# A change to a kernel

A Trainium2 kernel in Tile. Each change is traced through the code before it is run; then its result is given, and at the end why.

## The inputs

From the reference program:

~~~python
D_MODEL = 1024
BATCH = 1
SEQ = 256
DEPTH = 2
HEAD_DIM = 64
GDN_WIDTH = 3 * D_MODEL // 8
CONV_WIDTH = D_MODEL // 4
FOX_WIDTH = D_MODEL - GDN_WIDTH - CONV_WIDTH
MIX_WIDTH = GDN_WIDTH + CONV_WIDTH + FOX_WIDTH
GDN_HEADS = GDN_WIDTH // HEAD_DIM
FOX_HEADS = FOX_WIDTH // HEAD_DIM
GDN_SHORT_CONV = 4
GDN_CHUNK = 64
CONV_KERNEL = 31
FOX_BLOCK = 128
FFN_DENSE = ((8 * D_MODEL // 3 + 127) // 128) * 128
N_EXPERTS = 8
TOP_K = 2
FFN_EXPERT = 7 * D_MODEL // 2
MOE_BLOCK = 128
N_DENSE = (DEPTH + 1) // 2
N_MOE = DEPTH // 2
DEEPNORM_ALPHA = (2 * DEPTH) ** 0.25
DEEPNORM_BETA = (8 * DEPTH) ** -0.25
LN_EPS = 1e-5
NORM_EPS = 1e-6
IN_SIZES = (GDN_WIDTH, GDN_WIDTH, GDN_WIDTH, GDN_HEADS, GDN_HEADS, GDN_WIDTH,
            2 * CONV_WIDTH,
            FOX_WIDTH, FOX_WIDTH, FOX_WIDTH, FOX_HEADS)
IN_COLS = sum(IN_SIZES)
CHUNK = 64
WINDOW = 128
WIN_CHUNKS = WINDOW // CHUNK
BAND = (WIN_CHUNKS + 1) * CHUNK
ATTN_WIDTH = D_MODEL // 2
LRU_WIDTH = D_MODEL
def setup_inputs(seed=0):
    out = dict(first_inputs(seed))
    for name, value in second_inputs(seed + 1).items():
        if name != "x":
            out[name + "_2"] = value
    return out
def setup_inputs(seed=0):
    import zlib
    import numpy as np
    out = dict(_drawn_inputs(seed))
    spreads = {}
    factors = {'gdn_norm_w': 3.478,
     'cnv_dw_b': 3.565,
     'cnv_ln_g': 3.551,
     'cnv_ln_b': 7.442,
     'gate_bias_2': 3.543,
     'attn_sinks_2': 23.894,
     'lru_ba_2': 8.0,
     'lru_bx_2': 4.388,
     'mem_norm_2': 8.0,
     'conv_b_2': 2.873,
     'ffn2_norm_2': 4.315}
    for name, (base, spread) in spreads.items():
        noise = np.random.default_rng([zlib.crc32(name.encode()), seed]).standard_normal(out[name].shape)
        drawn = base * np.exp(spread * noise) if base else spread * noise
        out[name] = jnp.asarray(drawn.astype(out[name].dtype))
    for name, factor in factors.items():
        out[name] = (out[name] * factor).astype(out[name].dtype)
    return out
~~~

## The kernel

This version passes the check below. Parts that the changes do not touch are left out, as marked.

~~~python
import math
from contextlib import ExitStack
import numpy as np
import concourse.bass as bass
import concourse.tile as tile
from concourse import mybir
F32 = mybir.dt.float32
F32R = mybir.dt.float32r
BF16 = mybir.dt.bfloat16
I32 = mybir.dt.int32
AF = mybir.ActivationFunctionType
ALU = mybir.AluOpType
AX = mybir.AxisListType
PSUM = bass.MemoryType.PSUM
T = 256
D = 1024
KD = 8
FF = 2816
KF = 22
FE = 3584
NE = 8
ALPHA = 4.0 ** 0.25
CH = 2048
NEG = -1.0e30
LEVELS = (16, 32)
# ... lines 26 to 28 left out
    same = (j // 64) == (c // 64)
# ... lines 30 to 73 left out
C_OFF, C_ARR = _consts()
C_N = C_OFF["mL"][0]
C_F = (C_ARR.shape[1] - C_N) // 128
MASKS = ("mL", "mA", "mC") + tuple(f"M{b}" for b in LEVELS) + tuple(f"M_same{b}" for b in LEVELS + (64,))
def _cols(v):
    return np.ascontiguousarray(np.asarray(v).reshape(-1, 128).T)
# ... lines 80 to 88 left out
        cols[f"cdw{l}"] = g("cnv_dw_w")[l].reshape(31, 2, 128).transpose(2, 1, 0).reshape(128, 62)
        for n in ("cnv_dw_b", "cnv_ln_g", "cnv_ln_b", "ln_mix_g", "ln_mix_b", "ln_ffn_g", "ln_ffn_b"):
            cols[f"{n}{l}"] = _cols(g(n)[l])
        z6 = np.zeros(6, np.float32)
        rows[f"sbias{l}"] = np.concatenate([g("gdn_dt_bias")[l], z6, g("fox_f_bias")[l]])
        rows[f"alog{l}"] = np.concatenate([g("gdn_a_log")[l], z6, z6])
        for n in ("ffn1_norm", "mix_norm", "gate_bias", "conv_b", "lru_ba", "lru_bx", "lru_lambda",
                  "mem_norm", "ffn2_norm"):
            cols[f"{n}_2{l}"] = _cols(g(n + "_2")[l])
        cols[f"cw2{l}"] = g("conv_w_2")[l].reshape(4, 8, 128).transpose(2, 1, 0).reshape(128, 32)
        rows[f"sinks{l}"] = g("attn_sinks_2")[l]
    cols["final_norm"] = _cols(g("final_norm_2"))
    rows["sgn"] = np.concatenate([np.ones(6), -np.ones(12)]).astype(np.float32)
    return cols, rows
def _pack(d, axis):
    offs, arrs, o = {}, [], 0
    for k, v in d.items():
        n = v.shape[-1]
        offs[k] = (o, n)
        arrs.append(v)
        o += n
    return offs, np.ascontiguousarray(np.concatenate(arrs, axis))
_SHAPES = {
    'mix_scale': (2, 1024), 'gdn_conv_w': (2, 4, 1152), 'gdn_a_log': (2, 6), 'gdn_dt_bias': (2, 6),
    'gdn_norm_w': (2, 64), 'cnv_dw_w': (2, 31, 256), 'cnv_dw_b': (2, 256), 'cnv_ln_g': (2, 256),
    'cnv_ln_b': (2, 256), 'fox_f_bias': (2, 6), 'ln_mix_g': (2, 1024), 'ln_mix_b': (2, 1024),
    'ln_ffn_g': (2, 1024), 'ln_ffn_b': (2, 1024), 'ffn1_norm_2': (2, 1024), 'mix_norm_2': (2, 1024),
    'gate_bias_2': (2, 3072), 'attn_sinks_2': (2, 8), 'conv_w_2': (2, 4, 1024), 'conv_b_2': (2, 1024),
    'lru_ba_2': (2, 1024), 'lru_bx_2': (2, 1024), 'lru_lambda_2': (2, 1024), 'mem_norm_2': (2, 1024),
    'ffn2_norm_2': (2, 1024), 'final_norm_2': (1024,),
}
_z = {k: np.zeros(s, np.float32) for k, s in _SHAPES.items()}
_c, _r = _params(_z)
P_OFF, _pa = _pack(_c, 1)
R_OFF, _ra = _pack(_r, 0)
P_N, R_N = _pa.shape[1], _ra.shape[0]
SMALL = {
    'x': (128, KD, T), 'mem': (128, KD, T), 'cst': C_ARR.shape, 'pc': (128, P_N), 'pr': (1, R_N),
    'wrt': (128, KD, NE), 'lru': (2, 2, 128, 8, 64),
}
STREAM = {
    's1': 2 * D * 3218 + 2 * D * D + 3 * D * FF,
    'sm': NE * 3 * D * FE,
    's2': 2 * (D * 6400 + 512 * D + D * D + 512 * D + D * D + D * D + 6 * D * FF),
}
RAW = 4
NG2 = 12
CS = 1024
FIRST = 768
NHL = 4
NU = {'br': 32, 'm': 16, 'w': 18}
PSB = {'mm': 3, 'sm': 2, 'fx': 2, 'st': 1}
QPERM = [0, 4, 1, 5, 2, 6, 3, 7]
class K:
    def __init__(self, tc, nc, a, ctx):
        self.tc, self.nc, self.a, self.ctx = tc, nc, a, ctx
        self.log = {s: [] for s in STREAM}
        self.pos = {s: 0 for s in STREAM}
        self.cur = None
        ep = lambda **kw: ctx.enter_context(tc.tile_pool(**kw))
        self.base = ep(name="base", bufs=1)
        self.wp = ep(name="wp", bufs=1)
        self.pm = ep(name="pm", bufs=1, space=PSUM)
        self.ph = None
    def act(self, out, in_, func, bias=0.0, scale=1.0, **kw):
        if func == AF.Copy:
            return self.nc.scalar.activation(out, in_, func, scale=scale, **kw)
        return self.nc.scalar.activation(out, in_, func, bias=bias, scale=scale, **kw)
    def tt(self, out, a, b, op):
        return self.nc.vector.tensor_tensor(out=out, in0=a, in1=b, op=op)
    def ts(self, out, a, s1, op0, s2=None, op1=None):
        if op1 is None:
            return self.nc.vector.tensor_scalar(out=out, in0=a, scalar1=s1, scalar2=None, op0=op0)
        return self.nc.vector.tensor_scalar(out=out, in0=a, scalar1=s1, scalar2=s2, op0=op0, op1=op1)
    def stt(self, out, a, s, b, op0, op1):
        return self.nc.vector.scalar_tensor_tensor(out=out, in0=a, scalar=s, in1=b, op0=op0, op1=op1)
    def mm(self, out, l, r, start, stop, **kw):
        return self.nc.tensor.matmul(out, lhsT=l, rhs=r, start=start, stop=stop, skip_group_check=True, **kw)
    def mm3(self, out, lp, rp, start, stop):
        (lh, ll), (rh, rl) = lp, rp
        self.mm(out, lh, rh, start, False)
        self.mm(out, lh, rl, False, False)
        self.mm(out, ll, rh, False, stop)
    def tr(self, out, in_):
        n = in_.shape[0]
        return self.nc.tensor.transpose(out, in_, self.c("ident")[:n, :n])
    def split(self, h, l, src, scale=None):
        if scale is None:
            self.act(h, src, AF.Copy)
            self.tt(l, src, h.bitcast(F32), ALU.subtract)
        else:
            self.act(h, src, AF.Copy, scale=scale)
            self.stt(l, src, scale, h.bitcast(F32), ALU.mult, ALU.subtract)
    def c(self, n):
        o, w = C_OFF[n]
        return self.cst[:, o:o + w]
    def p(self, n, i=None):
        o, w = P_OFF[n]
        return self.pc[:, o:o + w] if i is None else self.pc[:, o + i:o + i + 1]
    def r(self, n):
        o, w = R_OFF[n]
        return self.pr[:, o:o + w]
    def setup(self):
        nc, a = self.nc, self.a
        self.pc = self.base.tile([128, P_N], F32, name="pc")
        self.pr = self.base.tile([128, R_N], F32, name="pr")
        self.cst = self.base.tile([128, C_N], F32, name="cst")
        self.wrt = self.base.tile([128, KD, NE], F32, name="wrt")
        self.ready = False
    def setup2(self):
        if self.ready:
            return
        self.ready = True
        nc, a = self.nc, self.a
        nc.scalar.dma_start(out=self.pc, in_=a['pc'])
        nc.scalar.dma_start(out=self.cst, in_=a['cst'][:, :C_N])
        nc.scalar.dma_start(out=self.pr, in_=a['pr'].to_broadcast([128, R_N]))
        f = self.base.tile([128, C_F, 128], F32, name="mk", tag="xz", bufs=2)
        nc.scalar.dma_start(out=f.rearrange("p a b -> p (a b)"), in_=a['cst'][:, C_N:])
        nc.scalar.dma_start(out=self.wrt, in_=a['wrt'])
        self.fmask = f
    def setup3(self):
        if self.ready == 2:
            return
        self.setup2()
        self.ready = 2
        nc, f = self.nc, self.fmask
        self.identb = self.base.tile([128, 128], BF16, name="identb")
        nc.vector.tensor_copy(out=self.identb, in_=self.c("ident"))
        t = self.base.tile([128, len(MASKS), 128], BF16, name="mkb")
        nc.gpsimd.tensor_copy(out=t, in_=f[:, :len(MASKS)])
        self.masks = {n: t[:, i] for i, n in enumerate(MASKS)}
        sel = self.base.tile([128, 512], F32R, name="selt")
        self.act(sel, f[:, len(MASKS):].rearrange("p a b -> p (a b)"), AF.Copy)
        self.selc = sel[:, :18]
        self.selq = sel[:, 128:].rearrange("p (i c) -> p i c", i=3)
        w = lambda n, m: self.base.tile([128, m], F32, name=n)
        self.negA, self.cdw, self.gnm = [], [], []
        self.hb = {n: [] for n in ("lru_ba", "lru_bx", "gate_bias")}
        lam, e, t = w("lam", 2 * KD), w("lspe", 2 * KD), w("lsp", 2 * KD)
        for l in range(2):
            nc.vector.tensor_copy(out=lam[:, l * KD:l * KD + KD], in_=self.p(f"lru_lambda_2{l}"))
        self.act(e, lam, AF.Abs)
        self.act(e, e, AF.Exp, scale=-1.0)
        self.act(e, e, AF.Ln, bias=self.c("one"))
        self.ts(t, lam, -1.0, ALU.mult, 0.0, ALU.max)
        self.tt(t, t, e, ALU.add)
        self.ts(t, t, -4.0, ALU.mult)
        self.lsp = [t[:, l * KD:l * KD + KD] for l in range(2)]
        for l in range(2):
            t = w(f"negA{l}", 18)
            self.act(t, self.r(f"alog{l}"), AF.Exp)
            self.negA.append(t)
            t = w(f"cdwh{l}", 62)
            self.ts(t, self.p(f"cdw{l}"), 0.5, ALU.mult)
            self.cdw.append(t)
            t = w(f"gnm{l}", 3)
            self.ts(t, self.p(f"mix_scale{l}")[:, 0:3], self.p(f"gnw{l}"), ALU.mult)
            self.gnm.append(t)
            for n in self.hb:
                t = w(f"{n}{l}", P_OFF[f"{n}_2{l}"][1])
                self.ts(t, self.p(f"{n}_2{l}"), 0.5, ALU.mult)
                self.hb[n].append(t)
    def run_pieces(self, st, pieces, pre=None):
        i = 0
        while i < len(pieces):
            n, j = 0, i
            while j < len(pieces) and n + pieces[j][4] <= (FIRST if pre and not i else CH):
                n += pieces[j][4]
                j += 1
            raw = self.load_chunk(st, pieces[i:j], n) if i or not pre else pre
            o = 0
            while i < j:
                w, m = 0, i
                while m < j and w + pieces[m][4] <= CS:
                    w += pieces[m][4]
                    m += 1
                hi = self.wp.tile([128, CS], F32R, name="hi", tag="hi", bufs=NHL)
                lo = self.wp.tile([128, CS], F32R, name="lo", tag="lo", bufs=NHL)
                self.act(hi[:, :w], raw[:, o:o + w], AF.Copy)
                self.tt(lo[:, :w], raw[:, o:o + w], hi[:, :w].bitcast(F32), ALU.subtract)
                o += w
                w = 0
                for q in pieces[i:m]:
                    yield q, (hi[:, w:w + q[4]], lo[:, w:w + q[4]])
                    w += q[4]
                i = m
    def raw(self):
        return self.wp.tile([128, CH], F32, name="raw", tag="raw", bufs=RAW)
    def load_chunk(self, st, pieces, n):
        off = self.pos[st]
        self.pos[st] += 128 * n
        self.log[st].append((tuple(pieces), off, n))
        raw = self.raw()
        src = self.a[st][off:off + 128 * n].rearrange("(p n) -> p n", p=128)
        self.nc.sync.dma_start(out=raw[:, :n], in_=src)
        return raw
    def bank(self, tag="mm", shape=(2, 256), dt=F32):
        return self.pm.tile([128] + list(shape), dt, name="ps_" + tag, tag=tag, bufs=PSB[tag])
    def sb(self, shape, name, dt=F32, bufs=1):
        return self.ph.tile([128] + list(shape), dt, name=name, tag=name, bufs=bufs)
    def projS(self, st, groups, K_, rhs, evict, korder=None, hook=None, pre=None):
        order = korder or list(range(K_))
        pieces = [(n, ix, k * 128, c0, 128) for g in groups for k in order for (n, ix, c0) in g]
        it = self.run_pieces(st, pieces, pre)
        i0 = 0
        for g in groups:
            banks = [self.bank() for _ in range((len(g) + 1) // 2)]
            for n, k in enumerate(order):
                rp = rhs(k)
                for j in range(len(g)):
                    _, lp = next(it)
                    self.mm3(banks[j // 2][:, j % 2], lp, rp, start=(n == 0 and (j % 2 == 0)), stop=(n == K_ - 1))
            if hook:
                hook()
            for j in range(0, len(g), 2):
                n = min(2, len(g) - j)
                evict(i0 + j, n, banks[j // 2][:, :n])
            i0 += len(g)
    def projM(self, st, name, idx, col0, w, K_, lhs, evict):
        pieces = [(name, idx, k * 128, col0, w) for k in range(K_)]
        it = self.run_pieces(st, pieces)
        banks = [self.bank(shape=(512,)) for _ in range(2)]
        for k in range(K_):
            lh, ll = lhs(k)
            _, rp = next(it)
            for t in range(2):
                s = slice(t * 128, t * 128 + 128)
                self.mm3(banks[t][:, :w], (lh[:, s], ll[:, s]), rp, start=(k == 0), stop=(k == K_ - 1))
        for t in range(2):
            evict(t, banks[t][:, :w])
    def stats(self, n, mean):
        st = self.bank("st", shape=(2, 2))
        keep = {}
        def mms(c, src, start, stop):
            for t in range(2):
                self.mm(st[:, t, c:c + 1], src[:, t * 128:t * 128 + 128], self.c("one"), start=start and t == 0, stop=stop)
        def add(c, z):
            last = c == n - 1
            if mean:
                if c == 0:
                    keep['z'] = z
# ... lines 331 to 333 left out
                else:
                    acc = keep.get('za')
                    if acc is None:
                        acc = keep['za'] = self.base.tile([128, T], F32, name="sz", tag="sz", bufs=1)
                    self.tt(acc, keep['z'], z, ALU.add)
                    keep['z'] = acc
            if c == 0:
                keep['q'] = self.base.tile([128, T], F32, name="sq", tag="sq", bufs=1)
# ... lines 342 to 351 left out
    def rstd(self, var, name):
        o = self.small([2], name + "_r")
        self.nc.gpsimd.tensor_tensor(out=o, in0=var, in1=self.c("mhalf"), op=ALU.pow)
        return o
    def small(self, shape, name, dt=F32, bufs=2):
        return self.base.tile([128] + list(shape), dt, name=name, tag=name, bufs=bufs)
    def ln_finish(self, st, n, eps):
# ... lines 359 to 368 left out
        for i, col in enumerate((r, mr)):
            for t in range(2):
                self.mm(b[:, i, t * 128:t * 128 + 128], col[:, t:t + 1].to_broadcast([128, 128]), self.c("ident"),
                        start=(i == 0 and t == 0), stop=True)
        return b
    def rms_finish(self, st, n=D):
        v = self.small([2], "rms_v")
        self.ts(v, st[:, :2, 1], 1.0 / n, ALU.mult, 1e-6, ALU.add)
        r = self.rstd(v, "rms")
        b = self.bank("sm", shape=(T,))
        for t in range(2):
            self.mm(b[:, t * 128:t * 128 + 128], r[:, t:t + 1].to_broadcast([128, 128]), self.c("ident"),
                    start=(t == 0), stop=True)
        R = self.small([T], "R", bufs=2)
        self.act(R, b, AF.Copy)
        return R, r
    def new_x(self, name):
        return self.base.tile([128, KD, T], F32, name=name, tag="xz", bufs=2)
    def new_hl(self):
        h = self.base.tile([128, KD, T], F32R, name="xh", tag="xh", bufs=1)
        l = self.base.tile([128, KD, T], F32R, name="xl", tag="xl", bufs=1)
        return h, l
    def tmp(self, name="tmp", shape=(T,), dt=F32):
        return self.base.tile([128] + list(shape), dt, name=name, tag="tmp", bufs=8)
    def xhl(self, k):
        return self.xh[:, k], self.xl[:, k]
    def phase(self):
        return self.tc.tile_pool(name="phase", bufs=1)
    def ffn(self, st, n1, n3, n2, idx, evict, R=None):
        h = self.ph.tile([128, KF, T], F32R, name="ffh", tag="ffh", bufs=1)
        l = self.ph.tile([128, KF, T], F32R, name="ffl", tag="ffl", bufs=1)
        def ev(i, n, ps):
            f = i // 2
            if R is not None:
                ab = self.sb([2, T], "ffab", bufs=3)
                self.tt(ab, ps, R[:, None, :].to_broadcast([128, 2, T]), ALU.mult)
            else:
                ab = ps
            s = self.tmp("ffs")
            self.act(s, ab[:, 0], AF.Silu)
            self.tt(s, s, ab[:, 1], ALU.mult)
            self.split(h[:, f], l[:, f], s)
        g0 = PSB['mm']
        fs = [list(range(g0))] + [[f] for f in range(g0, KF)]
        groups = [[(n, idx, f * 128) for f in g for n in (n1, n3)] for g in fs]
        self.projS(st, groups, KD, self.xhl, ev)
        groups = [[(n2, idx, 0), (n2, idx, 128)]] + [[(n2, idx, c * 128)] for c in range(2, KD)]
        self.projS(st, groups, KF, lambda k: (h[:, k], l[:, k]), evict)
    def resid_ln(self):
        z = self.new_x("z")
        st, add = self.stats(KD, True)
        x = self.x
        def ev(c0, n, ps):
            for i in range(n):
                c = c0 + i
                self.stt(z[:, c], x[:, c], ALPHA, ps[:, i], ALU.mult, ALU.add)
                add(c, z[:, c])
        return z, st, ev
    def ln_apply(self, z, b, gname, bname, hl=True, gain=None):
        x = self.new_x("x")
        h, l = self.new_hl() if hl else (None, None)
        st, add = self.stats(KD, False) if gain else (None, None)
        for c in range(KD):
            t1 = self.tmp()
            self.tt(t1, z[:, c], b[:, 0], ALU.mult)
            self.tt(t1, t1, b[:, 1], ALU.add)
            self.act(x[:, c], t1, AF.Identity, bias=self.p(bname, c), scale=self.p(gname, c))
            if gain:
                add(c, x[:, c])
            if hl:
                self.split(h[:, c], l[:, c], x[:, c], self.p(gain, c) if gain else None)
        self.x, self.xh, self.xl = x, h, l
        return st
    def ffn_block1(self, l):
        with self.phase() as self.ph:
            z, st, ev = self.resid_ln()
            self.ffn('s1', 'ffn_w1', 'ffn_w3', 'ffn_w2', l, ev)
            b = self.ln_finish(st, D, 1e-5)
            self.ln_apply(z, b, f"ln_ffn_g{l}", f"ln_ffn_b{l}")
    def resid_rms(self, scale, gain):
        z = self.new_x("z")
        st, add = self.stats(KD, False)
        x = self.x
        h, l = self.new_hl() if gain else (None, None)
        def ev(c0, n, ps):
            for i in range(n):
                c = c0 + i
                self.stt(z[:, c], ps[:, i], scale, x[:, c], ALU.mult, ALU.add)
                add(c, z[:, c])
                if gain:
                    self.split(h[:, c], l[:, c], z[:, c], self.p(gain, c))
        return z, st, h, l, ev
    def softmax_T(self, segs, sink=None, scale=1.0):
        ns = len(segs)
        m = self.small([2], "fmx", bufs=4)
        sm = self.small([2], "fsum", bufs=4)
        pp = self.ph.tile([128, 2, T], F32, name="fp", tag="fp", bufs=2)
        for j, (s, n) in enumerate(segs):
            self.nc.vector.tensor_reduce(out=m[:, j:j + 1], in_=s, axis=AX.X, op=ALU.max, negate=sink is None)
        if sink is not None:
            self.ts(m[:, :ns], m[:, :ns], sink, ALU.max, -1.0, ALU.mult)
        elif scale != 1.0:
            self.ts(m[:, :ns], m[:, :ns], scale, ALU.mult)
        for j, (s, n) in enumerate(segs):
            self.act(pp[:, j, :n], s, AF.Exp, bias=m[:, j:j + 1], scale=scale, accum_out=sm[:, j:j + 1])
        if sink is not None:
            es = self.small([2], "fes", bufs=4)
            self.act(es[:, :ns], m[:, :ns], AF.Exp, bias=sink)
            self.tt(sm[:, :ns], sm[:, :ns], es[:, :ns], ALU.add)
        self.nc.vector.reciprocal(sm[:, :ns], sm[:, :ns])
        pt = self.bank("fx", shape=(4, 128))
        i = 0
        for j, (s, n) in enumerate(segs):
            self.ts(pp[:, j, :n], pp[:, j, :n], sm[:, j:j + 1], ALU.mult)
            for kt in range(n // 128):
                self.tr(pt[:, i], pp[:, j, kt * 128:kt * 128 + 128])
                i += 1
        sT = self.ph.tile([128, 4, 128], F32, name="fpT", tag="fpT", bufs=3)
        self.act(sT[:, :i], pt[:, :i], AF.Copy)
        out, i = [], 0
        for s, n in segs:
            out.append(sT[:, i:i + n // 128])
            i += n // 128
        return out
    def mixer1(self, l, first=False):
        with self.phase() as self.ph:
            self._mixer1(l, first)
    def _mixer1(self, l, first):
        nc = self.nc
        x = self.x
        W = 'w_in'
        n0 = dict(q=0, k=384, v=768, gate=1164, ga=1548, gb=1804, fq=2060, fk=2444, fv=2828)
        cols = lambda n, m: [(W, l, n0[n] + i * 128) for i in range(m)]
        qkv = [self.g2("qkv") for _ in range(3)]
        fb = self.new_x("fb")
        gl, fq, fk = fb[:, 0:2], fb[:, 2:5], fb[:, 5:8]
        uu = self.sb([2, T], "uu")
        fv = self.sb([2, 384], "fv")
        G = self.sb([5, T], "G")
        def ev_qkv(i0, n, ps):
            for j in range(n):
                i = i0 + j
                if i < 2:
                    self.act(gl[:, i], ps[:, j], AF.Tanh, scale=0.5)
                    continue
                i -= 2
                acc = self.tmp("cacc")
                self.act(acc, ps[:, j], AF.Copy, scale=self.p(f"gcw{l}", i * 4 + 3))
                for s in (1, 2, 3):
                    self.stt(acc[:, s:], ps[:, j, :T - s], self.p(f"gcw{l}", i * 4 + 3 - s), acc[:, s:], ALU.mult, ALU.add)
                self.act(qkv[i // 3][:, i % 3], acc, AF.Silu)
        cl = cols('gb', 2) + cols('q', 9)
        pre = None
        if first:
            pre = self.load_chunk('s1', [(n, ix, 0, c0, 128) for (n, ix, c0) in cl[:6]], FIRST)
            self.load_rest()
            self.split_x()
        self.projS('s1', [cl[:6], cl[6:8], cl[8:10], cl[10:]], KD, self.xhl, ev_qkv, hook=self.setup2, pre=pre)
        self.setup3()
        a1 = self.small([2, 18], "a1", bufs=1)
        bc = lambda r: r[:, None, :].to_broadcast([128, 2, 18])
        def ev_v(t, ps):
            self.act(fv[:, t], ps[:, :384], AF.Copy)
            self.tt(a1[:, t], ps[:, 384:402], self.r(f"sbias{l}"), ALU.add)
        self.projM('s1', 'w_in_v', l, 0, 402, KD, self.xhl, ev_v)
        self.tt(a1, a1, bc(self.r("sgn")), ALU.mult)
        e1 = self.small([2, 18], "e1", bufs=1)
        self.act(e1, a1, AF.Abs)
        self.act(e1, e1, AF.Exp, scale=-1.0)
        self.act(e1, e1, AF.Ln, bias=self.c("one"))
        self.stt(a1, a1, 0.0, e1, ALU.max, ALU.add)
        val = self.small([2, 18], "val", bufs=1)
        self.stt(val, a1, -1.0, bc(self.negA[l]), ALU.mult, ALU.mult)
        g, lnb, logf = val[:, :, 0:6], val[:, :, 6:12], val[:, :, 12:18]
        oS = self.gdn(l, qkv, g, lnb)
        def ev_rest(i0, n, ps):
            for j in range(n):
                i = i0 + j
                if i < 2:
                    self.stt(uu[:, i], gl[:, i], 1.0, ps[:, j], ALU.add, ALU.mult)
                elif i < 5:
                    self.act(fq[:, i - 2], ps[:, j], AF.Copy, scale=0.125)
                elif i < 8:
                    self.act(fk[:, i - 5], ps[:, j], AF.Copy)
                else:
                    self.act(G[:, i - 8], ps[:, j], AF.Copy)
        cl = cols('ga', 2) + cols('fq', 3) + cols('fk', 3) + cols('gate', 3)
        self.projS('s1', [cl[i:i + 2] for i in range(0, 11, 2)], KD, self.xhl, ev_rest)
        mh, ml = self.new_hl()
        self.fox(l, fq, fk, fv, logf, mh, ml)
        self.conv_branch(l, uu, G)
        self.act(G, G, AF.Silu)
        for i in range(2):
            self.split(mh[:, 3 + i], ml[:, 3 + i], G[:, 3 + i], self.p(f"mix_scale{l}", 3 + i))
        self.gdn_out(l, oS, G, mh, ml)
        z, st, ev = self.resid_ln()
        order = [5, 6, 7, 3, 4, 0, 1, 2]
        groups = [[('w_out', l, c * 128) for c in range(0, 6)]] + [[('w_out', l, c * 128)] for c in range(6, 8)]
        self.projS('s1', groups, KD, lambda k: (mh[:, k], ml[:, k]), ev, korder=order)
        b = self.ln_finish(st, D, 1e-5)
        self.ln_apply(z, b, f"ln_mix_g{l}", f"ln_mix_b{l}")
    def g1(self, name):
        return self.ph.tile([128, 3, 128], F32, name=name, tag="g1", bufs=6)
    def g2(self, name, shape=(3, T)):
        return self.ph.tile([128] + list(shape), F32, name=name, tag="g2", bufs=NG2)
    def rows_r(self, src, ps_rows):
        n = src.shape[2]
        rx = self.ph.tile([128, 2, 128], F32, name="rx", tag="rx", bufs=1)
        self.nc.gpsimd.memset(rx, 0.0)
        hi = rx[:, :, 0:n]
        hr = self.small([2, 12], "rxh", F32R, bufs=1)
        self.act(hr[:, :, :n], src, AF.Copy)
        self.nc.vector.tensor_copy(out=hi, in_=hr[:, :, :n].bitcast(F32))
        self.tt(rx[:, :, 32:32 + n], src, hi, ALU.subtract)
        for t in range(2):
            self.tr(ps_rows[:, t], rx[:, t])
    def gdn(self, l, qkv, g, lnb):
        nc = self.nc
        q, k, v = qkv
        H = lambda i, par: 2 * i + par
        ss = self.bank("sm", shape=(2, 12))
        for i in range(6):
            sq = self.tmp("zq")
            self.act(sq, qkv[i // 3][:, i % 3], AF.Square)
            for t in range(2):
                self.mm(ss[:, t, 2 * i:2 * i + 2], sq[:, t * 128:t * 128 + 128], self.c("hsel"),
                        start=(i == 0 and t == 0), stop=True)
        lr = self.small([2, 12], "lr", bufs=1)
        self.act(lr, ss, AF.Ln, bias=self.c("eps6"))
        self.ts(lr, lr, -0.5, ALU.mult)
        gcp = self.bank("sm", shape=(2, 12))
        for t in range(2):
            self.mm(gcp[:, t, 0:6], self.c("U64"), g[:, t], start=(t == 0), stop=True)
            self.mm(gcp[:, t, 6:12], self.c("B64"), g[:, t], start=False, stop=True)
        rv = self.small([2, 12], "rv", bufs=1)
        cb, rA = rv[:, :, 0:6], rv[:, :, 6:12]
        self.tt(cb, lr[:, :, 6:12], gcp[:, :, 0:6], ALU.subtract)
        self.stt(rA, lr[:, :, 0:6], -math.log(8.0), gcp[:, :, 0:6], ALU.add, ALU.add)
        rL = self.small([2, 6], "rL", bufs=1)
        self.tt(rL, lr[:, :, 6:12], gcp[:, :, 0:6], ALU.add)
        self.tt(rL, rL, lnb, ALU.add)
        ex = self.small([2, 18], "ex", bufs=1)
        self.tt(ex[:, :, 6:12], cb, gcp[:, :, 6:12], ALU.add)
        rp = self.bank("sm", shape=(2, 128))
        self.rows_r(rv, rp)
        rows = self.ph.tile([128, T], F32R, name="rows", tag="rows", bufs=1)
        self.act(rows, rp.rearrange("p t c -> p (t c)"), AF.Copy)
        def decay(kind, mask, bias):
            out = [self.g2(f"dec{t}", (2, 3, 128)) for t in range(2)]
            for i in range(3):
                pd = self.bank("sm", shape=(2, 2, 128))
                self.mm(pd.rearrange("p a t c -> p (a t) c"), self.identb,
                        self.masks[mask][:, None, :].to_broadcast([128, 4, 128]), start=True, stop=False)
                for par in range(2):
                    hh = kind * 6 + H(i, par)
                    self.mm(pd[:, par].rearrange("p t c -> p (t c)"), self.selc[:, hh:hh + 1].to_broadcast([128, 128]),
                            rows, start=False, stop=True)
                for t in range(2):
                    for par in range(2):
                        self.act(out[t][:, par, i], pd[:, par, t], AF.Exp, bias=bias[:, t, H(i, par):H(i, par) + 1])
            return out
        def gram(dec, other):
            for t in range(2):
                s = slice(t * 128, t * 128 + 128)
                for par in range(2):
                    hp = slice(par * 64, par * 64 + 64)
                    pg = self.bank("sm", shape=(3, 128))
                    for i in range(3):
                        self.mm(pg[:, i], k[hp, i, s], other[hp, i, s], start=True, stop=True)
                    self.tt(dec[t][:, par], pg, dec[t][:, par], ALU.mult)
            return dec
        L = gram(decay(0, "mL", rL), k)
        six = lambda a: a.rearrange("p a i c -> p (a i) c")
        mk = lambda n: self.masks[n][:, None, :].to_broadcast([128, 6, 128])
        d16 = self.c("d16")[:, None, :].to_broadcast([128, 12, 16])
        At = [self.g2("A", (6, 128)) for _ in range(2)]
        dl = self.ph.tile([128, 12, 16], F32, name="dl", tag="dl", bufs=1)
        for t in range(2):
            self.tt(At[t], six(L[t]), mk("M_same16"), ALU.mult)
            nc.vector.tensor_reduce(out=dl[:, 6 * t:6 * t + 6], in_=At[t].rearrange("p m (r j) -> p m j r", j=16), axis=AX.X,
                                    op=ALU.add)
        self.tt(dl, d16, dl, ALU.subtract)
        xt = self.ph.tile([128, 12, 16], F32, name="xt16", tag="xt16", bufs=1)
        nc.vector.tensor_copy(out=xt, in_=d16)
        prod = self.ph.tile([128, 12 * 16], F32, name="xpr", tag="xpr", bufs=1)
        for i0 in range(0, 16, 2):
            dd = self.ph.tile([128, 2, 192], F32, name="dd", tag="dd", bufs=2)
            nc.gpsimd.tensor_tensor(out=dd, in0=dl.rearrange("p m j -> p (m j)")[:, None].to_broadcast([128, 2, 192]),
                                    in1=self.c("d16")[:, i0:i0 + 2, None].to_broadcast([128, 2, 192]), op=ALU.mult)
            pb = self.bank("sm", shape=(2, 12, 16))
            self.mm(pb.rearrange("p a m j -> p (a m j)"), self.c("B16"), dd.rearrange("p a n -> p (a n)"), start=True, stop=True)
# ... lines 660 to 666 left out
        X = [self.g2("X", (6, 128)) for _ in range(2)]
        XT = [self.g2("XT", (6, 128)) for _ in range(2)]
        def expand(t, n, b):
            r = 128 // b
            self.tt(XT[t].rearrange("p m (r j) -> p m r j", r=r), n[:, :, None, :].to_broadcast([128, 6, r, b]),
                    self.masks[f"M_same{b}"].rearrange("p (r j) -> p r j", r=r)[:, None].to_broadcast([128, 6, r, b]),
                    ALU.mult)
        for b in LEVELS:
            for t in range(2):
                A = At[t]
                nc.gpsimd.tensor_tensor(out=A, in0=six(L[t]), in1=mk(f"M{b}"), op=ALU.mult)
                if b == 16:
                    expand(t, xc[t], b)
# ... lines 680 to 692 left out
                n = self.ph.tile([128, 6, 2 * b], F32, name="xc", tag=f"xc{b}", bufs=2)
# ... lines 694 to 702 left out
        vb = self.g2("vb", (2, 6, 64))
        b64 = lambda s: s[:, :, None].to_broadcast([128, 6, 64])
        for t in range(2):
            pt = self.bank("sm", shape=(3, 128))
# ... lines 707 to 724 left out
        for i in range(3):
            for t in range(2):
                for par in range(2):
                    self.mm(pe[par * 64:par * 64 + 64, i, 2 * t:2 * t + 2],
                            g[:, t, H(i, par):H(i, par) + 1].to_broadcast([128, 64]), self.c("hsel"),
                            start=(i == 0 and t == 0), stop=True)
        eg = self.small([3, 4], "eg", bufs=1)
# ... lines 732 to 748 left out
        S = [None]
# ... lines 750 to 786 left out
    def gdn_out(self, l, oS, G, mh, ml):
        v = self.g2("gv")
        for i in range(3):
            sq = self.tmp("zq")
            self.act(sq, oS[:, i], AF.Square)
            pr = self.bank("sm", shape=(T,))
            self.mm(pr, self.c("B64"), sq, start=True, stop=True)
            self.ts(v[:, i], pr, 1.0 / 64, ALU.mult, 1e-6, ALU.add)
        self.act(v, v, AF.Sqrt)
        self.nc.vector.reciprocal(v, v)
# ... lines 797 to 818 left out
    def fox(self, l, fq, fk, fv, logf, mh, ml):
        pc = self.bank("fx", shape=(2, 6))
        self.mm(pc[:, 0], self.c("triU"), logf[:, 0], start=True, stop=True)
        self.mm(pc[:, 1], self.c("one").to_broadcast([128, 128]), logf[:, 0], start=False, stop=False)
        self.mm(pc[:, 1], self.c("triU"), logf[:, 1], start=False, stop=True)
        cc = self.small([2, 6], "fcc", bufs=1)
        self.act(cc, pc, AF.Copy)
        pr = self.bank("fx", shape=(2, 128))
        self.rows_r(cc, pr)
        cr = self.ph.tile([128, T], F32R, name="cr", tag="cr", bufs=1)
        self.act(cr, pr.rearrange("p t c -> p (t c)"), AF.Copy)
        for i in range(3):
            PT = []
            for par in range(2):
# ... lines 833 to 836 left out
                for t, a, n in ((0, 0, 128), (1, 256, 256)):
                    qt = slice(t * 128, t * 128 + 128)
                    self.mm(ps[:, a:a + T], self.selc[:, 12 + h:13 + h].to_broadcast([128, 128]), cr, start=(t == 0),
                            stop=False)
                    self.mm(ps[:, a:a + T], cr[:, qt], self.selc[:, h:h + 1].to_broadcast([128, T]), start=False,
                            stop=False)
                    self.mm(ps[:, a + n - 128:a + n], self.identb, self.masks["mC"], start=False, stop=False)
# ... lines 844 to 854 left out
    def moe(self, l):
        with self.phase() as self.ph:
            return self._moe(l)
    def _top1(self, lg, name):
        m = self.small([2], name + "m")
        self.nc.vector.tensor_reduce(out=m, in_=lg, axis=AX.X, op=ALU.max)
        bc = lambda z: z[:, :, None].to_broadcast([128, 2, NE])
        i8 = self.c("iota8")[:, None, :].to_broadcast([128, 2, NE])
        cand = self.small([2, NE], name + "c")
        self.tt(cand, lg, bc(m), ALU.is_equal)
# ... lines 865 to 870 left out
    def _moe(self, l):
# ... lines 872 to 874 left out
        for t in range(2):
            for k in range(KD):
                self.mm(lgp[:, t], x[:, k, t * 128:t * 128 + 128], self.wrt[:, k], start=(k == 0 and t == 0),
                        stop=(k == KD - 1))
        lg = self.small([2, NE], "lg")
# ... lines 880 to 890 left out
        self.tt(ge, ge, gr, ALU.mult)
        bc = lambda z: z[:, :, None].to_broadcast([128, 2, NE])
        gate = self.small([2, NE], "gatee")
        self.tt(gate, o1, bc(gr), ALU.mult)
# ... lines 895 to 900 left out
        self.mm(rp[:, 0], self.c("triS"), sel[:, 0], start=True, stop=True)
        self.mm(rp[:, 1], self.c("one").to_broadcast([128, 128]), sel[:, 0], start=False, stop=False)
        self.mm(rp[:, 1], self.c("triS"), sel[:, 1], start=False, stop=True)
        self.mm(rp[:, 2], self.c("one").to_broadcast([128, 128]), sel[:, 0], start=False, stop=False)
        self.mm(rp[:, 2], self.c("one").to_broadcast([128, 128]), sel[:, 1], start=False, stop=True)
        rank = self.small([2, NE], "rank")
        self.stt(rank, rp[:, 0:2], 1.0, sel, ALU.add, ALU.mult)
# ... lines 908 to 912 left out
        xth = self.base.tile([128, 2, KD, 128], F32R, name="xth", tag="xh", bufs=1)
        xtl = self.base.tile([128, 2, KD, 128], F32R, name="xtl", tag="xl", bufs=1)
# ... lines 915 to 939 left out
    def _experts(self, xth, xtl, rank, gate, acc, tile_):
        nc = self.nc
        NB = FE // 512
# ... lines 943 to 947 left out
        def prep(e0):
            oh = self.ph.tile([128, 2, 2, 128], F32R, name="oh", tag="oh", bufs=2)
# ... lines 950 to 952 left out
            h = self.ph.tile([128, KD, 2, 128], F32R, name="xgh", tag="xgh", bufs=2)
            lo = self.ph.tile([128, KD, 2, 128], F32R, name="xgl", tag="xgl", bufs=2)
# ... lines 955 to 962 left out
            oht = self.ph.tile([128, 2, 2, 128], F32R, name="oht", tag="oht", bufs=2)
# ... lines 964 to 977 left out
        def up(e, fb):
# ... lines 979 to 986 left out
            s = self.ph.tile([128, 4, 128], F32, name="es", tag="es", bufs=2)
# ... lines 988 to 991 left out
        def down(e, fb, s):
# ... lines 993 to 995 left out
            hh = self.ph.tile([128, 4, 128], F32R, name="hh", tag="hh", bufs=2)
            hl = self.ph.tile([128, 4, 128], F32R, name="hl", tag="hl", bufs=2)
            self.split(hh, hl, pt)
            if fb == 0:
                st['y'] = [self.pm.tile([128, 512], F32, name=f"py{i}", tag="fx", bufs=PSB["fx"]) for i in range(2)]
# ... lines 1001 to 1007 left out
            if fb == NB - 1:
                oht, gs = xg[e][2:]
                yh = self.ph.tile([128, KD, 128], F32R, name="yh", tag="yh", bufs=1)
                yl = self.ph.tile([128, KD, 128], F32R, name="yl", tag="yl", bufs=1)
# ... lines 1012 to 1032 left out
    def u(self, tag, name, dt=F32, shape=(T,)):
        return self.ph.tile([128] + list(shape), dt, name=name, tag=tag, bufs=NU[tag])
    def ffn_block2(self, n, l, st, gain):
        with self.phase() as self.ph:
            R, _ = self.rms_finish(st)
# ... lines 1038 to 1040 left out
            def evict(c0, n_, ps):
                if not box:
                    box['r'] = self.resid_rms(0.5, gain)
                box['r'][4](c0, n_, ps)
# ... lines 1045 to 1048 left out
    def mem_kv(self, l):
        mt = self.raw().rearrange("p (k t) -> p k t", k=KD)
        self.nc.sync.dma_start(out=mt, in_=self.a['mem'])
        st, add = self.stats(KD, False)
# ... lines 1053 to 1059 left out
        W = 'w_mem_kv_2'
        km = [self.u("w", "km") for _ in range(4)]
        vm = [[self.u("w", "vm") for _ in range(2)] for _ in range(2)]
        def ev_k(i0, n, ps):
            for j in range(n):
                self.tt(km[i0 + j], ps[:, j], R, ALU.mult)
        def ev_v(t, ps):
            for i in range(2):
                self.act(vm[t][i], ps[:, i * T:i * T + T], AF.Copy, scale=r[:, t:t + 1])
        pr = lambda k: (mh[k], ml[k])
        self.projS('s2', [[(W, l, i * 128) for i in range(4)]], KD, pr, ev_k)
        self.projM('s2', W, l, 512, 512, KD, pr, ev_v)
        return km, vm
    def mixer2(self, l, st):
        with self.phase() as self.ph:
            return self._mixer2(l, st)
    def _mixer2(self, l, st):
        nc = self.nc
        W = 'w_in_2'
        R, r = self.rms_finish(st)
        Rb = lambda n: R[:, None, :].to_broadcast([128, n, T])
        o = dict(q=0, k=512, v=640, xr=768, yr=1792, cq=2816, g=3328)
        cols = lambda n, m: [(W, l, o[n] + i * 128) for i in range(m)]
        xr = self.new_x("xr")
        def lru_in(i0, n, ps):
            for j in range(n):
                i = i0 + j
                raw = self.tmp("xraw")
                self.tt(raw, ps[:, j], R, ALU.mult)
                self.act(xr[:, i], raw, AF.Identity, scale=self.p(f"cw2{l}", i * 4 + 3), bias=self.p(f"conv_b_2{l}", i))
                for s in (1, 2, 3):
                    self.stt(xr[:, i, s:], raw[:, :T - s], self.p(f"cw2{l}", i * 4 + 3 - s), xr[:, i, s:],
                             ALU.mult, ALU.add)
        cl = cols('xr', KD)
        self.projS('s2', [cl[:6], cl[6:]], KD, self.xhl, lru_in)
        lw = self.lru_load(l)
        A2 = self.raw().rearrange("p (k t) -> p k t", k=KD)
        aa = [self.u("w", "aa") for _ in range(KD)]
        gi = []
# ... lines 1099 to 1120 left out
        def ev_y(i0, n, ps):
            self.tt(yr[:, i0:i0 + n], ps, Rb(n), ALU.mult)
# ... lines 1123 to 1132 left out
        def ev_q(i0, n, ps):
            for j in range(n):
                i = i0 + j
                if i < 4:
                    self.stt(qs[i], ps[:, j], 0.125, R, ALU.mult, ALU.mult)
                else:
                    self.tt(kT, ps[:, j], R, ALU.mult)
# ... lines 1140 to 1145 left out
        for i in range(4):
            PT = []
            for kv in range(2):
# ... lines 1149 to 1152 left out
                ss = self.ph.tile([128, 384], F32, name="ss", tag="ss", bufs=2)
# ... lines 1154 to 1166 left out
        def ev_c(i0, n, ps):
            for j in range(n):
                self.tt(cq[i0 + j], ps[:, j], R, ALU.mult)
# ... lines 1170 to 1173 left out
        for i in range(4):
# ... lines 1175 to 1177 left out
            PT = self.softmax_T([(ps[:, t], T) for t in range(2)], scale=128.0 ** -0.5)
# ... lines 1179 to 1185 left out
        def ev_g(c):
            def ev(i, n, ps):
                gg = self.u("w", "gg")
                self.tt(gg, ps[:, 0], R, ALU.mult)
                self.act(gg, gg, AF.Tanh, scale=0.5, bias=self.hb["gate_bias"][l][:, i * KD + c:i * KD + c + 1])
                gates[c, i] = gg
            return ev
# ... lines 1193 to 1200 left out
                def ev(i, n_, ps):
                    self.stt(g, g, 1.0, ps[:, 0], ALU.add, ALU.mult)
# ... lines 1203 to 1208 left out
        NG = 5
# ... lines 1210 to 1220 left out
    def load_x(self, ap):
        x = self.x = self.new_x("x")
        self.nc.sync.dma_start(out=x[:, :2], in_=ap[:, :2])
    def load_rest(self):
        self.nc.sync.dma_start(out=self.x[:, 2:], in_=self.a['x'][:, 2:])
    def split_x(self, gain=None):
        self.xh, self.xl = self.new_hl()
        for c in range(KD):
            self.split(self.xh[:, c], self.xl[:, c], self.x[:, c], self.p(gain, c) if gain else None)
    def x_stats(self):
        st, add = self.stats(KD, False)
        for c in range(KD):
            add(c, self.x[:, c])
        return st
    def final(self, st, out):
        R, _ = self.rms_finish(st)
        y = self.new_x("y")
        for c in range(KD):
            self.stt(y[:, c], self.x[:, c], self.p("final_norm", c), R, ALU.mult, ALU.mult)
            self.nc.sync.dma_start(out=out[:, c], in_=y[:, c])
# ... lines 1241 to 1254 left out
    def run(self, out):
        self.load_x(self.a['x'])
        self.setup()
        self.mixer1(0, True)
        self.ffn_block1(0)
        self.mixer1(1)
        st = self.moe(1)
        for l in range(2):
            st = self.ffn_block2('ffn1', l, st, f"mix_norm_2{l}")
            st = self.mixer2(l, st)
            st = self.ffn_block2('ffn2', l, st, "ffn1_norm_21" if l == 0 else None)
        self.final(st, out)
# ... lines 1267 to 1282 left out
def _stream(inp, log, size):
    out = np.empty((size,), np.float32)
    cache = {}
    for pieces, off, n in log:
        dst = out[off:off + 128 * n].reshape(128, n)
        o = 0
        for name, idx, row, col, w in pieces:
            if (name, idx) not in cache:
                cache[name, idx] = _weight(inp, name, idx)
            dst[:, o:o + w] = cache[name, idx][row:row + 128, col:col + w]
            o += w
    return out
def _smalls(inp):
    g = lambda n: np.asarray(inp[n])
    tl = lambda m: np.ascontiguousarray(m.T.reshape(KD, 128, T).transpose(1, 0, 2))
    cols, rows = _params(inp)
    lru = np.stack([g('lru_wa_2'), g('lru_wx_2')], 1)
    return {
        'x': tl(g('x')[0]), 'mem': tl(g('mem_2')[0]), 'cst': C_ARR, 'pc': _pack(cols, 1)[1],
        'pr': _pack(rows, 0)[1][None, :],
        'wrt': np.ascontiguousarray(g('moe_router')[0].reshape(KD, 128, NE).transpose(1, 0, 2)),
        'lru': np.ascontiguousarray(lru.reshape(2, 2, 8, 2, 64, 64).transpose(0, 1, 3, 4, 2, 5)).reshape(2, 2, 128, 8, 64),
    }
def _build(nc, tc_cls, main):
    a = {}
    for n, s in SMALL.items():
        a[n] = nc.dram_tensor("in_" + n, list(s), F32, kind="ExternalInput").ap()
    for n, s in STREAM.items():
        a[n] = nc.dram_tensor("in_" + n, [s], F32, kind="ExternalInput").ap()
    out = nc.dram_tensor("out_0", [128, KD, T], F32, kind="ExternalOutput").ap()
    with tc_cls(nc) as tc:
        with ExitStack() as ctx:
            k = K(tc, nc, a, ctx)
            main(k, out)
    return k
def kernel(**inputs):
    import concourse.bacc as _bacc
    import concourse.tile as _tile
    from concourse.bass_utils import run_bass_kernel_spmd as _run
    nc = _bacc.Bacc("TRN2", target_bir_lowering=False, num_devices=1)
    k = _build(nc, _tile.TileContext, lambda k, out: k.run(out))
    arrays = {"in_" + n: v for n, v in _smalls(inputs).items()}
    for n, s in STREAM.items():
        arrays["in_" + n] = _stream(inputs, k.log[n], s)
    r = _run(nc, [arrays], core_ids=[0])
    y = r.results[0]["out_0"]
    return np.ascontiguousarray(y.transpose(2, 1, 0).reshape(T, D))[None]
~~~

## The check

Each version is built for the chip and then run in the instruction-level simulator with its race detector on. The run must end, and the outputs must be finite and agree with the reference within bounds. A version can fail by a data race, a semaphore race, a deadlock, NaN or inf, wrong values, a read of memory that it has not written, or a refusal by the build. The simulator fills memory that was never written with NaN and refuses most reads of bytes that still belong to an earlier tile. Tile gives a tile its slot at its first write; tiles of one tag take their slots in the order in which the code first writes them, while other ready work may be reordered; a deadlock over slots is found when the kernel is built.

## Change 1, to the kernel above

~~~diff
--- before.py
+++ after.py
@@ -201,18 +201,17 @@
         self.ready = True
         nc, a = self.nc, self.a
         nc.scalar.dma_start(out=self.pc, in_=a['pc'])
+    def setup3(self):
+        if self.ready == 2:
+            return
+        self.setup2()
+        self.ready = 2
+        nc, a = self.nc, self.a
         nc.scalar.dma_start(out=self.cst, in_=a['cst'][:, :C_N])
         nc.scalar.dma_start(out=self.pr, in_=a['pr'].to_broadcast([128, R_N]))
         f = self.base.tile([128, C_F, 128], F32, name="mk", tag="xz", bufs=2)
         nc.scalar.dma_start(out=f.rearrange("p a b -> p (a b)"), in_=a['cst'][:, C_N:])
         nc.scalar.dma_start(out=self.wrt, in_=a['wrt'])
-        self.fmask = f
-    def setup3(self):
-        if self.ready == 2:
-            return
-        self.setup2()
-        self.ready = 2
-        nc, f = self.nc, self.fmask
         self.identb = self.base.tile([128, 128], BF16, name="identb")
         nc.vector.tensor_copy(out=self.identb, in_=self.c("ident"))
         t = self.base.tile([128, len(MASKS), 128], BF16, name="mkb")
@@ -524,12 +523,12 @@
             self.load_rest()
             self.split_x()
         self.projS('s1', [cl[:6], cl[6:8], cl[8:10], cl[10:]], KD, self.xhl, ev_qkv, hook=self.setup2, pre=pre)
-        self.setup3()
         a1 = self.small([2, 18], "a1", bufs=1)
         bc = lambda r: r[:, None, :].to_broadcast([128, 2, 18])
         def ev_v(t, ps):
             self.act(fv[:, t], ps[:, :384], AF.Copy)
             self.tt(a1[:, t], ps[:, 384:402], self.r(f"sbias{l}"), ALU.add)
+        self.setup3()
         self.projM('s1', 'w_in_v', l, 0, 402, KD, self.xhl, ev_v)
         self.tt(a1, a1, bc(self.r("sgn")), ALU.mult)
         e1 = self.small([2, 18], "e1", bufs=1)
~~~

### Trace

1. The diff, in order.
 - Hunk 1a: `setup2` now ends after the DMA of `pc`. It no longer loads `cst`, `pr`, `mk` and `wrt`.
 - Hunk 1b: `setup3` takes over those four scalar-queue DMAs, including the tile `mk` (tag `xz`, bufs 2). `self.fmask` is dropped and `f` becomes a local.
 - Hunk 2: the call `self.setup3()` moves below the `a1`, `bc` and `ev_v` definitions, still ahead of `projM`. Tiles touched: `pc`, `pr`, `cst`, `wrt`, `mk`. No PSUM bank or shape changes.

2. Names. Is anything from `cst`, `pr` or `fmask` read before `setup3` writes it?
 - In layer 0, `split_x` uses `self.split(...)` with `gain=None`, so neither constants nor `pc`.
 - `ev_qkv` reads `self.p(f"gcw{l}", ...)`, which is `pc`. The hook runs ahead of `evict` in `projS`, so the DMA of `pc` precedes that read.
 - `ev_v` reads `self.r(f"sbias{l}")`. It is called inside `projM`, after `setup3` has issued the DMA of `pr`.
 - `f` is used only inside `setup3`, and the printed lines show no other reader of `fmask`.
 - No unwritten read arises here.

3. The guards. The first hook call finds `ready` False and sets it True; hook calls 2 to 4 return. `setup3` finds `ready` True rather than 2 (in Python `True == 2` is false), calls `setup2`, which returns, then sets 2. In layer 1 both return at once. Each DMA is issued exactly once.

4. Hunk 2 on its own. The lines hopped over are `self.small([2, 18], "a1", bufs=1)`, a lambda and a function definition. `a1` is first written in `ev_v`, so no instruction changes place through this move.

5. Space. `MASKS` has 3 + 2 + 3 = 8 entries and `selt` takes 512 columns, or 4 more blocks, so `mk` needs 12 × 128 × 4 = 6144 bytes per partition. The `xz` slot is sized by `[KD, T]`, 8 × 256 × 4 = 8192 bytes. It fits as before, and nothing grows.

6. Tag `xz`, two slots. In which order are its tiles first written?
 - Before the change: `x` in `load_x`; `mk` in the hook of group 0; `fb` in the evictions of group 0 through `self.act(gl[:, i], ps[:, j], AF.Tanh, scale=0.5)`; `z` in `resid_ln`. `fb` waited for `mk` to be released. The readers of `mk`, namely `nc.gpsimd.tensor_copy(out=t, in_=f[:, :len(MASKS)])` and `self.act(sel, f[...])`, depend only on its DMA, so they could run ahead.
 - After the change: `x` takes one slot, `fb` takes the other at `i = 0` of group 0, `mk` is third, `z` is fourth. `mk` can be written only once `x` or `fb` is released.

7. Can `x` be released before `mk` is written? A late reader of `x` is in `resid_ln`: `self.stt(z[:, c], x[:, c], ALPHA, ps[:, i], ALU.mult, ALU.add)`. Its `ps` comes from the `w_out` projection over `mh`, `ml`. Those follow `fox` and `gdn_out`, where `order` takes chunks 5, 6, 7 first. `gdn` uses `self.masks[mask]` and `self.selc` in `decay`, both copied out of `mk`. So `x` waits for `mk`. In addition `z` itself sits behind `mk` in the tag's order.

8. Can `fb` be released instead? Its slices are `gl = fb[:, 0:2]`, `fq = fb[:, 2:5]`, `fk = fb[:, 5:8]`.
 - `gl` is read and `fq`, `fk` written in `ev_rest`, which might be scheduled early.
 - `fq` and `fk` are then passed to `fox`. The lines there that consume them are left out.
 - The printed lines of each trip accumulate into `ps` with `self.selc[:, 12 + h:13 + h]` and `self.masks["mC"]`, both products of `mk`. Over 3 trips of `i` and 2 of `par`, score banks can be recycled only after those accumulations are consumed. The `fx` tag has 2 banks, and `softmax_T` takes its `pt` from it.
 - Score reads of `fq` for the later trips therefore cannot all finish without `mk`, so `fb` stays occupied too.

9. The cycle by hand: the DMA of `mk` waits for a slot from `x` or `fb`. `fb` waits for `fox`, which waits for `selt` and `mkb`. `x` waits for `resid_ln`, which waits for `gdn_out` and `fox`. `selt` and `mkb` wait for the DMA of `mk`. Reordering of ready work does not help, since `fb` comes before `mk` in the tag's write order.

10. Remaining places. `wrt` is behind `mk` in the code but is needed only in `_moe`. DMA stays on the scalar queue with the same operands. The Trainium skill says, in its DMA page, that completion is told by the semaphore; Tile supplies those waits, so no new race appears.

11. Weighing. The slot cycle on `xz` is present on every schedule and is met at build time, before any value exists. The one unseen piece is the exact consumption of `fq` and `fk` in `fox`; the `x` side of the cycle is fully printed. The forecast is a deadlock over slots.

Verdict before the run: it deadlocks (chance of passing: 3 in 100).

### Result

The version deadlocked.

~~~text
DeadlockException: Deadlock detected!
Tile mk_491 (needed by I-492, InstDMACopy from kernel.py::213) is waiting for a slot of tag 'xz' of pool 'base' (bufs=2); all of that tag's slots are held by fb_76, x_64.
Tile hi_1926 (needed by I-1928, InstActivation from kernel.py::155) is waiting for a slot of tag 'hi' (without tag= or offset=, a tile's tag is its name) of pool 'wp' (bufs=4); all of that tag's slots are held by hi_1810, hi_1838, hi_1868, hi_1896.
Tile raw_2280 (needed by I-2281, InstDMACopy from kernel.py::283) is waiting for a slot of tag 'raw' (without tag= or offset=, a tile's tag is its name) of pool 'wp' (bufs=4); all of that tag's slots are held by raw_1924, raw_2012, raw_2164, raw_2222.
If the tiles on a line above must be live at the same time, raise bufs= for their tag or give some of them another tag.
  line 1322, in kernel: k = _build(nc, _tile.TileContext, lambda k, out: k.run(out))
  line 1312, in _build: with tc_cls(nc) as tc:
~~~

## Trying a fix

Steps 6 and 9 found it: `mk_491`, third in tag `xz` with bufs=2, waits for `fb_76` and `x_64`. The `hi_1926` and `raw_2280` lines are likely the weight stream stalled behind it. `mk` needs a slot that neither tile holds; tag `raw` rotates freely there.

~~~diff
--- before.py
+++ after.py
@@ -210,6 +210,7 @@
         nc.scalar.dma_start(out=self.cst, in_=a['cst'][:, :C_N])
         nc.scalar.dma_start(out=self.pr, in_=a['pr'].to_broadcast([128, R_N]))
-        f = self.base.tile([128, C_F, 128], F32, name="mk", tag="xz", bufs=2)
-        nc.scalar.dma_start(out=f.rearrange("p a b -> p (a b)"), in_=a['cst'][:, C_N:])
+        mk = self.raw()[:, :C_F * 128]
+        nc.scalar.dma_start(out=mk, in_=a['cst'][:, C_N:])
+        f = mk.rearrange("p (a b) -> p a b", b=128)
         nc.scalar.dma_start(out=self.wrt, in_=a['wrt'])
         self.identb = self.base.tile([128, 128], BF16, name="identb")
~~~

The 12 × 128 = 1536 columns fit in the 2048 of a `raw` tile, so no space is added. At `setup3` all chunks of the first projection are already loaded, and their splits free a slot. The two copies into `mkb` and `selt` release it again. Tag `xz` then runs `x`, `fb`, `z`, as in layer 1. The remaining risk is the rearranged slice or an early read of `cst` in a left-out line; both look small. Chance of passing: 93 in 100.

The patched version passed the check.

The patched version passed in the simulator's check; it was not run on a chip. That confirms that `mk` in tag `raw` removes the slot cycle and that its 1536 columns fit. The patch cures the fault and keeps all four DMAs in `setup3`. It gives up one of the four `raw` slots to `mk` until `mkb` and `selt` are written. Another place to mend is `setup2`, by putting the `mk` load back there, at the price of that part of the change. That the `hi_1926` and `raw_2280` lines follow from the same stall stays likely: the run shows only that all three are gone together.

## Why change 1 failed

The deciding rule, from the stated check, is that a tile takes its slot at its first write and that tiles of one tag are first written in code order. Before the change the hook, which runs ahead of `evict` in `projS`, loaded `mk`, so `mk` came before `fb` in its tag. It needed only its own load and the two copies out of it to give its slot on to `fb`.

On a chip. The build stops while the instructions are being ordered, so no program exists and nothing reaches a chip.

The trace in hindsight. The forecast was right, by the right cause. Steps 6 to 9 decided it. The `x` side needs only the last sentence of step 7: the printed line in `resid_ln` that reads `x` writes `z`, and `z` stands behind `mk` in the tag, so `x` cannot be released before `mk` has had a slot. Step 8 rested partly on left-out lines of `fox`, and its claim that score banks cannot be recycled was an inference; the result settles that `fb_76` still held its slot. The space count of step 5 holds. The trace did not foresee the `hi` and `raw` waits, which likely follow from the same stall. The patched version's pass bears out the cycle on `xz` as the cause and showed no second fault.

To carry over. When the first write of a tile of a shared tag is moved, list that tag's tiles by first write again. For each tile that has to wait for a slot, check that at least one holder ahead of it can be released without data from the waiting tile and without a slot for a tile behind it in the tag.
